# A change to a kernel

A Trainium2 kernel in raw Bass. Each change is traced through the code before it is run; then its result is given, and at the end why.

## The inputs

From the reference program:

~~~python
D_MODEL = 1024
BATCH = 1
SEQ = 512
DEPTH = 1
N_GROUPS = 4
GROUP_WIDTH = D_MODEL // N_GROUPS
HEAD_DIM = 64
GROUP_HEADS = GROUP_WIDTH // HEAD_DIM
CONV_CH = GROUP_WIDTH
CONV_WIDTH = 3
NSA_HEADS = GROUP_HEADS
CMP_LEN = 32
CMP_STRIDE = 16
SLC_LEN = 64
N_SLC = 16
WINDOW = 512
CMP_HIDDEN = GROUP_WIDTH
MLA_HEADS = GROUP_HEADS
Q_LORA = 3 * GROUP_WIDTH // 4
KV_LORA = GROUP_WIDTH // 2
NOPE_DIM = HEAD_DIM
ROPE_DIM = HEAD_DIM // 2
V_DIM = HEAD_DIM
ROPE_THETA = 10000.0
SB_HEADS = GROUP_HEADS
N_BUCKETS = 32
MAX_DISTANCE = 128
D_FF = 4 * D_MODEL
Q_BLOCK = 128
EPS = 1e-6
A_SIZES = [CONV_CH] * 3
NSA_SIZES = [NSA_HEADS * HEAD_DIM] + [HEAD_DIM] * 6 + [3 * NSA_HEADS]
MLA_SIZES = [Q_LORA, KV_LORA, ROPE_DIM]
SB_SIZES = [SB_HEADS * HEAD_DIM] * 3
IN_SIZES = A_SIZES + NSA_SIZES + MLA_SIZES + SB_SIZES
IN_COLS = sum(IN_SIZES)
f32 = jnp.float32
DEPTH_2 = 2
N_MIXERS = 2
CONV_WIDTH_2 = 31
HGRN_HEADS = 8
HGRN_DK = D_MODEL // HGRN_HEADS
CHUNK = 64
def setup_inputs(seed=0):
    out = dict(first_inputs(seed))
    for name, value in second_inputs(seed + 1).items():
        if name != "x":
            out[name + "_2"] = value
    return out
def setup_inputs(seed=0):
    import zlib
    import numpy as np
    out = dict(_drawn_inputs(seed))
    spreads = {}
    factors = {'conv_b': 6.911,
     'nsa_q_norm': 8.0,
     'nsa_k_norm': 8.0,
     'mla_q_a_norm': 7.399,
     'mla_kv_norm': 5.377,
     'mla_q_norm': 8.0,
     'mla_k_norm': 7.435,
     'out_norm_w': 3.776,
     'norm2_w': 3.689,
     'norm1_g_2': 6.578,
     'norm2_g_2': 9.257,
     'ada_b_2': 4.506,
     'conv_dw_b_2': 64.0,
     'conv_ln_g_2': 64.0,
     'conv_ln_b_2': 200.0,
     'hgrn_lb_logits_2': 8.0,
     'hgrn_gn_g_2': 26.929}
    for name, (base, spread) in spreads.items():
        noise = np.random.default_rng([zlib.crc32(name.encode()), seed]).standard_normal(out[name].shape)
        drawn = base * np.exp(spread * noise) if base else spread * noise
        out[name] = __import__('jax').numpy.asarray(drawn.astype(out[name].dtype))
    for name, factor in factors.items():
        out[name] = (out[name] * factor).astype(out[name].dtype)
    return out
~~~

## The kernel

This version passes the check below. Parts that the changes do not touch are left out, as marked.

~~~python
import math
from contextlib import ExitStack
import numpy as np
import concourse.bass as bass
from concourse import mybir
F32 = mybir.dt.float32
F32R = mybir.dt.float32r
I32 = mybir.dt.int32
BF16 = mybir.dt.bfloat16
ALU = mybir.AluOpType
ACT = mybir.ActivationFunctionType
AXX = mybir.AxisListType.X
S = 512
D = 1024
KC = 8
# ... lines 16 to 21 left out
NSPLIT = 2
# ... lines 23 to 34 left out
COFF = {}
# ... lines 36 to 39 left out
NCON = _o
# ... lines 41 to 69 left out
def interleave(*tasks):
    live = [[list(steps), n, 0] for steps, n in tasks]
    out = []
    while live:
        x = min(live, key=lambda v: (v[2] + 1) / v[1])
        x[2] += 1
        if x[0]:
            out += x[0].pop(0)
        else:
            live.remove(x)
    return out
def wide(v, *dims):
    return bass.AP(v.tensor, v.offset, [list(v.ap[0])] + [list(d) for d in dims])
class Engine:
# ... lines 84 to 86 left out
    def wait_ge(self, sem, value):
        if value > self.met.get(id(sem), 0):
            self.e.wait_ge(sem, value)
            self.met[id(sem)] = value
# ... lines 91 to 96 left out
    def load_table(self, func):
        want = TABLES.get(func)
        if want and self.table != want:
            self.table = want
            self.e.preload_act_table_set(want)
    def act(self, out, in_, func, **kw):
        self.load_table(func)
        return self.e.activation(out, in_, func, **kw)
class Names:
    pass
class Banks:
# ... lines 108 to 112 left out
        self.mm = 0
    def claim(self, key, b, readers=1, told=True):
        assert key not in self.of
        before = self.emptied[b]
        self.used[b] += told
        self.emptied[b] += readers
        self.of[key] = (b, self.used[b], self.emptied[b])
        return b, before
# ... lines 121 to 125 left out
    def full(self, key):
        b, n, _ = self.of[key]
        return self.full_[b], n
    def evac(self, key):
        b, _, n = self.of[key]
        return self.evac_[b], n
# ... lines 132 to 137 left out
def chunk(c, parts=4):
    return [[("w", c, q, parts)] for q in range(parts)]
def jobs(lo, hi):
    out = []
    for k in range(lo, hi + 3):
        turn = []
# ... lines 144 to 159 left out
    for at, step in more:
        turns[at].append(step)
    return turns
def mix_steps():
# ... lines 164 to 171 left out
    two = chunk(6) + chunk(7) + chunk(8) + chunk(9)
    two = behind(two, *((h + 2, ("rev", h)) for h in range(4)), *((h + 3, ("reve", h)) for h in range(4)), (8, ("t8add",)))
# ... lines 174 to 191 left out
    early, late = four + passes[:-9], passes[-9:]
# ... lines 193 to 196 left out
class Job:
    def __init__(self, k):
        self.k = k
        self.s, self.p, self.u = k % 2, k % 3, k % 4
        self.kind = "mla" if k < 16 else "sb" if k < 32 else "nsa"
# ... lines 202 to 204 left out
        self.h = r % 4
        self.n = 128 * (self.i + 1)
# ... lines 207 to 241 stand in the diff
NU = {"mix": 0, "ffn": 1, "conv": 2, "m0": 3, "hgrn": 4, "m1": 5, "final": 6}
HH = {n: 8 * i for i, n in enumerate(("mix", "wout", "ffn", "conv", "cout", "m0", "hgrn", "hout", "m1"))}
HL = {"mix": 0, "wout": 8, "ffn": 10, "conv": 18, "cout": 26, "m0": 34, "hgrn": 42, "hout": 50, "m1": 58}
HH_OUT = {c: n for n, c in enumerate(OUT_ORDER)}
FIRST = {"ffn": ("ffn1", 0), "conv": ("cin", 0), "m0": ("m01", 0), "hgrn": ("hin", 0), "m1": ("m11", 0)}
# ... lines 247 to 250 left out
def allocate(nc, ctx, a):
    P = Program()
    P.nc, P.a = nc, a
    def sb(name, shape, dt=F32, where=ctx):
        return where.enter_context(nc.sbuf_tensor(name, shape, dt))
    def sem(name):
        return ctx.enter_context(nc.semaphore(name))
    P.PS = [ctx.enter_context(nc.psum_tensor(f"ps{i}", [128, 512], F32)) for i in range(8)]
    P.own = {n: sem("own_" + n) for n in ("pe", "act", "dve", "sp")}
    Z = P.Z = Names()
    Z.full, Z.evac = [sem(f"full{b}") for b in range(8)], [sem(f"evac{b}") for b in range(8)]
    P.banks = Banks(Z.full, Z.evac)
    Z.x, Z.con, Z.mla, Z.ns, Z.oh, Z.sc, Z.sc2, Z.mask = (sem(n) for n in (
        "x_in", "con_in", "mla_in", "ns_in", "oh_in", "scr_out", "scr_in", "mask_in"))
    Z.cond_in = [sem(f"cond_in{i}") for i in range(2)]
    Z.ring = [sem(f"ring{i}") for i in range(NRAW)]
    Z.out = sem("stored")
    Z.whi, Z.wlo, Z.ada, Z.mod, Z.cw1, Z.cond = (sem(n) for n in (
        "w_hi", "w_lo", "ada_col", "mod", "cw1_used", "cond"))
    Z.sq, Z.acc, Z.rs, Z.xn, Z.hh, Z.hl = (sem(n) for n in ("sq", "acc", "rs", "xn", "hh", "hl"))
    Z.sqr, Z.fh, Z.fl = (sem(n) for n in ("hid", "hid_hi", "hid_lo"))
    (Z.kr, Z.sqm, Z.bsum, Z.inv, Z.lat, Z.rot, Z.qr, Z.rq, Z.sb, Z.kk, Z.t8, Z.zeros, Z.bl, Z.pa, Z.pd, Z.lg, Z.hs,
     Z.kc, Z.cl, Z.ce, Z.cp, Z.yasq, Z.yan, Z.gr, Z.yn, Z.gate) = (sem("m_" + n) for n in (
        "kr", "sqm", "bsum", "inv", "lat", "rot", "qr", "rq", "sb", "kk", "t8", "zeros", "bl", "pa", "pd", "lg", "hs",
        "kc", "cl", "ce", "cp", "yasq", "yan", "gr", "yn", "gate"))
# ... lines 276 to 283 stand in the diff
    P.hl = sb("hl", [128, KC, S], F32R)
    P.raw = [sb(f"raw{i}", [128, KC, QC]) for i in range(NRAW)]
    P.WH = [sb(f"wh{i}", [128, KC, QC], F32R) for i in range(NSPLIT)]
    P.WL = [sb(f"wl{i}", [128, KC, QC], F32R) for i in range(NSPLIT)]
    P.vec = sb("vec", [128, NVEC])
    P.con = sb("con", [128, 384])
    P.epst = sb("epst", [128, 1])
    P.mod = sb("mod", [128, 96])
    P.ag = sb("ag", [128, 32])
    P.R = sb("R", [128, S])
    P.ident, P.ones, P.bd = P.con[:, 0:128], P.con[:, 128:256], P.con[:, 256:384]
    P.sq = [sb(f"nrm_sq{i}", [128, S]) for i in range(2)]
    P.acc = sb("nrm_acc", [128, S])
    M = P.M = Names()
    with ExitStack() as ph:
        M.y = sb("my", [128, 4, 768], where=ph)
        M.vtok = sb("mvt", [128, 4, 384], where=ph)
        M.vml = sb("mvm", [128, 4, 256], where=ph)
        M.L = [sb(f"mL{i}", [128, S], where=ph) for i in range(2)]
        M.P = [sb(f"mP{i}", [128, S], where=ph) for i in range(2)] + [P.acc]
        M.PT = [sb(f"mPT{i}", [128, S], where=ph) for i in range(2)]
        M.st1 = sb("mst", [128, 16], where=ph)
        M.tA, M.tB = P.sq
        M.sqT = [sb(f"msq{i}", [128, S], where=ph) for i in range(2)]
        M.skT = [sb(f"msk{i}", [128, S], where=ph) for i in range(2)]
        M.T8 = sb("mT8", [128, 4, S], where=ph)
        M.qn = [sb(f"mqn{i}", [128, S], where=ph) for i in range(2)]
        M.ks = sb("mks", [128, S], where=ph)
        M.kw = sb("mkw", [128, S], where=ph)
        M.kc2 = [sb(f"mkc{i}", [128, S], where=ph) for i in range(2)]
        M.G = sb("mG", [128, 4, 12], where=ph)
        M.rel = sb("mrel", [32, 4], where=ph)
        M.cw2 = sb("mcw2", [128, 2, 2, 64], where=ph)
        M.vcz = sb("mvcz", [128, 4, 64], where=ph)
        M.hd = sb("mhd", [128, 2, 2, 32], where=ph)
        M.kcT = sb("mkcT", [128, 32], where=ph)
        M.sc = sb("msc", [128, 4, 16], where=ph)
        M.ms = sb("mms", [128, 128], where=ph)
        M.mc = sb("mmc", [128, S], where=ph)
        M.qh = sb("mqh", [128, 4, S], where=ph)
        M.kh = sb("mkh", [128, 4, S], where=ph)
        M.rq = sb("mrq", [128, 2, 16], where=ph)
        M.g96 = sb("mg96", [128, 1], where=ph)
        X = P.xT
        M.cs = X[:, 0:2, :].rearrange("p a b -> p (a b)")
        M.cos, M.sin = M.cs[:, 0:S], M.cs[:, S:2 * S]
        M.wq = X[:, 2:4, :]
        M.wkv = X[:, 4, :]
        M.cq = [X[:, 5, :], X[:, 6, :]]
        M.kv = X[:, 7, :]
        Xf = X[:, 0:3, :].rearrange("p a b -> p (a b)")
        M.C = [Xf[:, 0:S + 1], Xf[:, S + 1:2 * S + 2]]
        M.SQ = [M.tA, M.P[0], M.P[1], M.L[1]]
        M.kraw = M.L[0]
        M.rot = M.PT
        M.stage = M.sqT[0]
        M.junk = M.tB[:, 0:256]
        M.yf = M.y[:, :, :].rearrange("p a b -> p (a b)")
        M.oh = [M.yf[0:32, 512:1024], M.yf[0:32, 1536:1664]]
        M.rev = M.yf[:, 2304:2432]
        M.t8 = M.T8[0:4, 0:2, :].rearrange("p a b -> p (a b)")
        qf = M.qh[:, :, :].rearrange("p a b -> p (a b)")
        kf = M.kh[:, :, :].rearrange("p a b -> p (a b)")
        M.bl = [qf[:, 496 * x:496 * x + 496].rearrange("p (a b) -> p a b", a=16) for x in range(2)]
        M.PcT = qf[:, 992:1504]
        M.Lc, M.Ok, M.Pc = (kf[:, 512 * x:512 * x + 512].rearrange("p (a b) -> p a b", a=16) for x in range(3))
        M.hid = kf[0:31, 512:768]
        M.va, M.vb = kf[:, 1536:2048], qf[:, 1504:2018]
        M.ya = M.kc2
    P.scr = nc.dram_tensor("scr", [4, 640], F32).ap()
    P.F = {}
# ... lines 355 to 375 left out
    H = P.H = Names()
    with ExitStack() as ph:
        H.y = sb("hy", [128, 8, S], where=ph)
        H.msk = sb("hmsk", [128, 7, 128], I32, ph)
        H.W = [sb(f"hW{i}", [128, 4, S], where=ph) for i in range(2)]
        H.WB = sb("hWB", [128, 2, S], where=ph)
# ... lines 382 to 391 stand in the diff
        H.omlb = sb("homlb", [128, 8], where=ph)
    P.slabs = slab_list()
    P.index = {s: n for n, s in enumerate(P.slabs)}
    P.split_order = [n for n, s in enumerate(P.slabs) if s[0] in SPLIT_KINDS]
    P.split_pos = {n: p for p, n in enumerate(P.split_order)}
    P.spent = {}
    P.early = {name: P.split_pos[P.index[slab]] + 1 for name, slab in FIRST.items()}
    P.cw1_spent = {}
    return P
def V(P, name, i=0, n=1, p=128):
# ... lines 402 to 409 left out
def pieces(P, p, part=None):
# ... lines 411 to 414 left out
def diag(x):
# ... lines 416 to 432 left out
def pe_project(pe, P, key, slab, m, need, xh=None, xl=None, M=128, order=range(KC), bank=None, parts=1):
    Z, PS = P.Z, P.PS
    p = P.split_pos[P.index[slab]]
    xh = xh or (lambda k: P.hh[:, k, :])
    xl = xl or (lambda k: P.hl[:, k, :])
    b, before = P.banks.claim_mm(key) if bank is None else P.banks.claim(key, bank)
    wh, wl = P.WH[p % NSPLIT], P.WL[p % NSPLIT]
    c = slice(128 * m, 128 * m + M)
    out = PS[b][0:M, :]
    pe.wait_ge(Z.evac[b], before)
    pe.wait_ge(Z.wlo, p + 1)
    n = len(order)
    for i, k in enumerate(order):
        for w in need(k):
            pe.wait_ge(*w)
        pe.e.matmul(out, wh[:, k, c], xh(k), start=i == 0, stop=False)
        pe.e.matmul(out, wh[:, k, c], xl(k), start=False, stop=False)
        t = pe.e.matmul(out, wl[:, k, c], xh(k), start=False, stop=i == n - 1)
        if i == n - 1:
            t.then_inc(Z.full[b], 1)
            P.spent[p] = P.banks.full(key)
        elif (i + 1) % (n // parts) == 0:
            yield
    yield
def pe_whole(*args, **kw):
    for _ in pe_project(*args, **kw):
        pass
def pe_pair(a, b):
    for _ in zip(a, b):
        pass
def pe_row_sum(pe, P, name):
    Z, n = P.Z, NU[name] + 1
    b, before = P.banks.claim_mm(("row", name))
# ... lines 466 to 470 left out
    if name in FIRST:
        b, before = P.banks.claim(("idle", name), 7, readers=0, told=False)
        pe.wait_ge(Z.evac[b], before)
        for _ in range(6):
            pe.e.matmul(P.PS[b][:, 0:384], P.ones, P.con[:, :], start=True, stop=True)
def normed(P, name):
    return lambda k: [(P.Z.hl, HL[name] + k + 1)]
def pe_out(pe, P, name, need, begun=()):
# ... lines 479 to 487 left out
    Z, F, f = P.Z, P.F[name], 32 * ("ffn", "m0", "m1").index(name)
# ... lines 489 to 498 left out
def pe_mix(pe, P):
    Z, M, PS, banks = P.Z, P.M, P.PS, P.banks
    mm, tr = pe.e.matmul, pe.e.transpose
    ident, ones = P.ident, P.ones
    live = {}
    def take(key, b, readers=1, told=True):
        _, before = banks.claim(key, b, readers=readers, told=told)
        pe.wait_ge(Z.evac[b], before)
        return PS[b], b
    def take_mm(key):
        b, before = banks.claim_mm(key)
# ... lines 510 to 514 left out
    for step in MIX_STEPS:
        kind = step[0]
        if kind == "w":
            c, q, parts = step[1:]
# ... lines 519 to 522 left out
        elif kind == "lsum":
            o, _ = take("cq", 6, told=False)
# ... lines 525 to 528 left out
            o, _ = take("kv", 7, told=False)
# ... lines 530 to 552 left out
        elif kind == "nsum":
            u = "n" + str(step[1])
            o, _ = take(u, 5 + step[1], told=False)
            x = squares(u)
            mm(o[:, :], P.bd, x[:, :], start=True, stop=True).then_inc(Z.bsum, 1)
        elif kind == "ksum":
            u = "k" + str(step[1])
            o, _ = take(u, 2 + step[1], told=False)
# ... lines 561 to 571 left out
        elif kind == "tok":
# ... lines 573 to 575 left out
            pe.wait_ge(*banks.evac(("w", c)))
            for j in range(4):
                t = tr(o[:, j * p:(j + 1) * p], src[0:p, j * 128:(j + 1) * 128], ident[0:p, 0:p])
            t.then_inc(Z.full[b], 1)
        elif kind == "bias":
            pe.wait_ge(Z.ns, 48)
            pe.wait_ge(Z.oh, 48)
            for x, n in enumerate((512, 128)):
                o, b = take(("bias", x), 2 + x)
                mm(o[0:4, 0:n], M.rel[:, :], M.oh[x], start=True, stop=True).then_inc(Z.full[b], 1)
        elif kind == "rev":
            o, b = take(step, 7)
            pe.wait_ge(Z.sc2, 16)
            mm(o[:, :], M.rev, M.T8[:, step[1], :], start=True, stop=True).then_inc(Z.full[b], 1)
        elif kind == "qk":
            J = JOBS[step[1]]
            hp = slice(64 * (J.h % 2), 64 * (J.h % 2) + 64)
# ... lines 593 to 613 left out
        elif kind == "av":
            J = JOBS[step[1]]
            o, _ = take(step, 6)
# ... lines 617 to 646 left out
        elif kind == "cmpt":
            x = step[1]
            o, _ = take(step, 7)
# ... lines 650 to 665 left out
        elif kind == "kcs":
            o, _ = take("kcsum", 7, told=False)
# ... lines 668 to 724 left out
def pe_conv(pe, P):
    Z, C, PS, banks = P.Z, P.C, P.PS, P.banks
    mm = pe.e.matmul
# ... lines 728 to 731 left out
    for j in range(KC):
# ... lines 733 to 735 left out
        b, before = banks.claim(("tap", j), 4 + i)
# ... lines 737 to 744 left out
    _, before = banks.claim("mean", 2)
    pe.wait_ge(Z.evac[2], before)
    pe.wait_ge(Z.ysum, 6)
    mm(PS[2][:, :], P.ones, P.acc[:, :], start=True, stop=False)
    pe.wait_ge(*banks.evac(("tap", 7)))
    mm(PS[2][:, :], P.ones, C.y[:, 7, :], start=False, stop=True).then_inc(Z.full[2], 1)
    _, before = banks.claim("var", 3, told=False)
    pe.wait_ge(Z.evac[3], before)
    for j in range(KC):
        pe.wait_ge(Z.var_sq, j + 1)
        mm(PS[3][:, :], P.ones, C.sg[j % 2][:, :], start=j == 0, stop=j == 7).then_inc(Z.var, 1)
# ... lines 756 to 762 stand in the diff
        nonlocal lvl
        lvl += 1
        return 2 + (lvl - 1) % 2
    for step in HGRN_STEPS:
# ... lines 767 to 783 stand in the diff
            pe.wait_ge(Z.evac[b], before)
            pe.wait_ge(Z.ds, h + 1)
            for j in range(4):
                s = slice(j * 128, (j + 1) * 128)
                t = mm(PS[b][:, s], H.kk[:, s], H.qs[h % 2][:, s], start=True, stop=True)
            t.then_inc(Z.full[b], 1)
        elif kind == "lv":
            h, l = step[1:]
            w = level_arrays(H, h, l)
            b, before = banks.claim(step, level_bank())
            pe.wait_ge(Z.evac[b], before)
# ... lines 795 to 801 left out
        elif kind == "x128":
            h, w = step[1], level_arrays(H, step[1], 7)
            b, before = banks.claim(step, level_bank())
# ... lines 805 to 810 left out
        elif kind == "x256":
            h, w = step[1], level_arrays(H, step[1], 8)
            for d in range(2):
                b, before = banks.claim(("x256", h, d), 6 - d)
                q0 = 256 * (1 - d)
                pe.wait_ge(Z.evac[b], before)
                pe.wait_ge(Z.up, 8 * h + 8)
                pe.wait_ge(Z.sw, 8 * h + 8)
                for x in range(2):
                    j = 2 * d + x
                    t = mm(PS[b][:, x * 256:(x + 1) * 256], w[:, K1, j * 128:(j + 1) * 128], w[:, Q1, q0:q0 + 256],
                           start=True, stop=True)
                t.then_inc(Z.full[b], 1)
        elif kind == "pv":
            h = step[1]
            _, before = banks.claim(step, 5)
            pe.wait_ge(Z.evac[5], before)
# ... lines 828 to 842 stand in the diff
                _, before = banks.claim(("ns", h // 4), 7, told=False)
                pe.wait_ge(Z.evac[7], before)
            pe.wait_ge(Z.os, h + 1)
            mm(PS[7][32 * g:32 * g + 32, :], P.ones[:, 0:32], H.tmp[:, :], start=True, stop=True).then_inc(Z.ns, 1)
        elif kind == "sc":
            h, g = step[1], step[1] % 4
            _, before = banks.claim(step, 6)
            pe.wait_ge(Z.evac[6], before)
# ... lines 851 to 853 left out
        elif kind == "hout":
            begun = [pe_project(pe, P, ("hout", c), ("hout", c // 2), c % 2, normed(P, "hout"), parts=8, bank=b)
# ... lines 856 to 875 left out
def act_split(act, P, p, part=None):
    if p >= len(P.split_order):
        return
    Z, n = P.Z, P.split_order[p]
# ... lines 880 to 884 left out
def act_slab(act, P, slab, part=None):
    p = P.split_pos[P.index[slab]] + 1
    if p not in P.early.values():
        act_split(act, P, p, part)
def act_copy(act, P, key, dst, part=slice(0, 128), cols=slice(0, 512)):
# ... lines 890 to 892 left out
def act_rsqrt(act, P, b, p, n, cols=slice(0, 512)):
# ... lines 894 to 898 left out
    Z, n = P.Z, NU[name]
# ... lines 900 to 914 left out
def act_rsqrt_of(act, P, key, p, n, cols=slice(0, 512)):
    P.ln_evac = P.banks.evac(key)[1]
    act_rsqrt(act, P, P.banks.bank(key), p, n, cols)
def act_norm(act, P, name, shift=None):
    Z = P.Z
# ... lines 920 to 937 left out
    Z, F, f = P.Z, P.F[name], 32 * ("ffn", "m0", "m1").index(name)
# ... lines 939 to 967 left out
        act.did(act.act(o, o, ACT.Ln, scale=1.0 / n, bias=P.epst[0:p, :]))
# ... lines 969 to 972 left out
def act_mix(act, P):
    Z, M, PS, banks = P.Z, P.M, P.PS, P.banks
# ... lines 975 to 980 left out
    for step in MIX_STEPS:
        kind = step[0]
        if kind == "w":
            c, q, parts = step[1:]
# ... lines 985 to 1201 left out
def act_conv(act, P):
    Z, C, PS, banks = P.Z, P.C, P.PS, P.banks
    def gate(j):
# ... lines 1205 to 1231 left out
def act_swap(act, P, h, l):
    Z, H, B = P.Z, P.H, 2 ** l
    if l:
        act.wait_ge(Z.up, 8 * h + l)
        act.wait_ge(*P.banks.full(("lv", h, l - 1)))
    else:
        act.wait_ge(Z.w, 2 * h + 2)
        if h:
            act.wait_ge(*P.banks.full(("x128", h - 1)))
    dst, src = level_arrays(H, h, l + 1)[:, 0:2, :], H.W[h % 2][:, K2:Q2 + 1, :]
    run = [[S, 2], [4 * B, 128 // B], [1, 2 * B]]
    act.act(wide(dst[:, 0, B:B + 1], *run), wide(src[:, 0, B:B + 1], *run), ACT.Copy).then_inc(Z.sw, 1)
def act_hgrn(act, P):
    Z, H, PS, banks = P.Z, P.H, P.PS, P.banks
    act.wait_ge(Z.lbd, 1)
    act.act(H.lb[:, :], H.lb[:, :], ACT.Sigmoid).then_inc(Z.lb, 1)
    for step in HGRN_STEPS:
# ... lines 1249 to 1257 stand in the diff
            b = banks.bank(key)
            act.wait_ge(*banks.full(key))
            if w == 0:
                if h >= 2:
                    act.wait_ge(*banks.full(("x256", h - 2, 1)))
                act.act(H.qs[i][:, :], PS[b][:, :], ACT.Sigmoid).then_inc(Z.qsig, 1)
            elif w in (1, 2):
                act.act(H.F[i][:, w - 1, :], PS[b][:, :], ACT.Sigmoid).then_inc(Z.f, 1)
# ... lines 1266 to 1285 stand in the diff
            if h:
                act.wait_ge(*banks.full(("pv", h - 1)))
            b = banks.bank(step)
            act.act(diag(H.AT), PS[b][:, :].rearrange("p (j t) -> p j t", j=4), ACT.Copy).then_inc(Z.evac[b], 1)
        elif kind == "lv":
            act_swap(act, P, *step[1:])
        elif kind == "x128":
# ... lines 1293 to 1295 left out
            act.act(wide(H.AT[:, 0, 128:129], [2 * S + 256, 2], [S - 128, 2], [1, 128]),
                    PS[b][:, :].rearrange("p (a x t) -> p a x t", a=2, x=2), ACT.Copy).then_inc(Z.evac[b], 1)
        elif kind == "x256":
            for d in range(2):
# ... lines 1300 to 1302 left out
                act.act(H.AT[:, 2 * d:2 * d + 2, q0:q0 + 256], PS[b][:, :].rearrange("p (x t) -> p x t", x=2),
                        ACT.Copy).then_inc(Z.evac[b], 1)
        elif kind == "pv":
            h = step[1]
            act.wait_ge(*banks.full(step))
            if h:
# ... lines 1309 to 1317 stand in the diff
            if n == 3:
                act.wait_ge(*banks.full(("sc", 3)))
# ... lines 1320 to 1326 stand in the diff
                act.wait_ge(Z.y7, 1)
            else:
                act.wait_ge(*banks.evac(("sc", h)))
            act.act(P.hh[:, h, :], H.y[:, h, :], ACT.Copy).then_inc(Z.hh, 1)
    act.load_table(ACT.Ln)
# ... lines 1332 to 1339 left out
    Z = P.Z
# ... lines 1341 to 1362 left out
def dve_split(dve, P, p, part=None):
    if p >= len(P.split_order):
        return
    Z, n = P.Z, P.split_order[p]
# ... lines 1367 to 1372 left out
def dve_slab(dve, P, slab, part=None):
    p = P.split_pos[P.index[slab]] + 1
    if p not in P.early.values():
        dve_split(dve, P, p, part)
def dve_sum_squares(dve, P, name, c):
    Z, n = P.Z, NU[name]
# ... lines 1379 to 1382 left out
def dve_norm(dve, P, name, gain, shift=None):
    Z, n = P.Z, NU[name]
# ... lines 1385 to 1412 left out
def dve_out(dve, P, name, after, gate=None):
# ... lines 1414 to 1418 left out
def dve_ffn(dve, P, name, after, gate=None):
    Z, F, f = P.Z, P.F[name], 32 * ("ffn", "m0", "m1").index(name)
# ... lines 1421 to 1459 left out
        for w, (gname, sc) in enumerate((("g1", 8), ("g2", 32))):
# ... lines 1461 to 1465 left out
def dve_mix(dve, P):
    Z, M, PS, banks = P.Z, P.M, P.PS, P.banks
# ... lines 1468 to 1472 left out
    for step in MIX_STEPS:
        kind = step[0]
        if kind == "w":
            c, q, parts = step[1:]
# ... lines 1477 to 1531 left out
        elif kind == "qk":
# ... lines 1533 to 1539 left out
            if J.soft:
# ... lines 1541 to 1554 left out
                if J.kind == "mla":
                    dve.wait_ge(*banks.evac(step))
                    dve.wait_ge(*banks.evac("rq"))
                    tt(low, low, M.rq[:, 0, 4 * J.h + J.i:4 * J.h + J.i + 1], ALU.mult).then_inc(Z.sb, 1)
            else:
                dve.wait_ge(Z.ns, 48)
                tt(PS[b][:, n - 128:n], PS[b][:, n - 128:n], M.ms[:, :], ALU.add).then_inc(Z.lg, 1)
        elif kind == "scan":
            J = JOBS[step[1]]
            n = J.n
            C, p = M.C[J.s], M.P[J.p][:, 0:n]
# ... lines 1566 to 1704 left out
def dve_conv(dve, P):
    Z, C, PS, banks = P.Z, P.C, P.PS, P.banks
# ... lines 1707 to 1709 left out
    def gate(j):
# ... lines 1711 to 1754 left out
    for j in range(KC + 1):
        if j < KC:
            tt(C.y[:, j, :], C.y[:, j, :], P.R[:, :], ALU.mult).then_inc(Z.yr, 1)
        if j:
            dve.wait_ge(Z.hh, HH["cout"] + j)
            tt(P.hl[:, j - 1, :], C.pr[(j - 1) % 2][:, :], P.hh[:, j - 1, :].bitcast(F32),
               ALU.subtract).then_inc(Z.hl, 1)
    dve_out(dve, P, "cout", "m0", lambda c: mcol(P, 0, 2, c))
def dve_hgrn(dve, P):
    Z, H, PS, banks = P.Z, P.H, P.PS, P.banks
    tt, ts, stt = dve.e.tensor_tensor, dve.e.tensor_scalar, dve.e.scalar_tensor_tensor
    dve.e.tensor_tensor(H.lb[:, :], V(P, "lb", 8, 8), V(P, "lb", 0, 8), ALU.subtract).then_inc(Z.lbd, 1)
    dve.wait_ge(Z.lb, 1)
    dve.did(ts(H.omlb[:, :], H.lb[:, :], -1.0, 1.0, ALU.mult, ALU.add))
    def step_up(h, l):
        B, n = 2 ** l, S >> l
        w, now, new = H.W[h % 2], level_arrays(H, h, l), level_arrays(H, h, l + 1)
        off = S - (S >> (l - 1)) if l else 0
        f = H.T[:, :, off:off + n] if l else H.F[h % 2][:, :, :]
# ... lines 1774 to 1781 stand in the diff
        if l < 7:
            dve.wait_ge(Z.sw, 8 * h + l + 1)
            tt(inner(w[:, K2, :], B), inner(now[:, K1, :], B), totals(f, n, 0, 1, 3, 0, B), ALU.mult)
            t = tt(inner(w[:, Q2, :], B), inner(now[:, Q1, :], B), totals(f, n, 0, 0, 3, 1, B), ALU.mult)
        t.then_inc(Z.up, 1)
        if l < 7:
            tv = f.rearrange("p d (n two) -> p d n two", two=2)
            to = off + n if l else 0
            dve.did(tt(H.T[:, :, to:to + n // 2], tv[:, :, :, 0], tv[:, :, :, 1], ALU.mult))
    def place(h, l):
        b = banks.bank(("lv", h, l))
        dve.wait_ge(*banks.full(("lv", h, l)))
        dve.wait_ge(*banks.evac(("diag", h)))
        dve.wait_ge(Z.mask, 16)
        if l:
            dve.wait_ge(*banks.evac(("lv", h, l - 1)))
        dve.e.copy_predicated(diag(H.AT), wide(H.msk[:, l, :], [0, 4], [1, 128]),
                              PS[b][:, :].rearrange("p (j t) -> p j t", j=4)).then_inc(Z.evac[b], 1)
    for step in HGRN_STEPS:
# ... lines 1801 to 1809 stand in the diff
            b = banks.bank(key)
            if w == 0:
                dve.wait_ge(Z.qsig, h + 1)
                tt(H.qs[i][:, :], H.qs[i][:, :], PS[b][:, :], ALU.mult).then_inc(Z.evac[b], 1)
            elif w in (1, 2):
# ... lines 1815 to 1824 left out
                   ALU.mult).then_inc(Z.w, 1)
                if w == 2:
# ... lines 1827 to 1833 stand in the diff
            h, l = step[1:]
            step_up(h, l)
            if l:
                place(h, l - 1)
# ... lines 1838 to 1847 stand in the diff
            else:
                dve.wait_ge(Z.rs, RS["y7"])
                stt(y, PS[5][:, :], V(P, "gn", h), P.R[:, :], ALU.mult, ALU.mult).then_inc(Z.evac[5], 1)
                dve.wait_ge(*banks.evac(("pv", 7)))
                tt(y, y, H.sg[i][:, :], ALU.mult).then_inc(Z.y7, 1)
        elif kind == "sc":
# ... lines 1854 to 1856 left out
            dve.wait_ge(*banks.evac(("pv", h)))
# ... lines 1858 to 1867 left out
    Z = P.Z
# ... lines 1869 to 1889 left out
def sync_program(e, P):
    sp = Engine(e, P.own["sp"])
    Z, M, C, H, a, banks = P.Z, P.M, P.C, P.H, P.a, P.banks
    dma = sp.e.dma_start
# ... lines 1894 to 1903 left out
        kind, i = P.slabs[n]
        dma(P.raw[n % NRAW][:, :, :], a[kind][i]).then_inc(Z.ring[n % NRAW], 16)
    def shifts(j):
# ... lines 1907 to 1910 left out
        for g in range(4):
            for s in range(4):
                dma(C.u4[i][32 * s:32 * s + 32, g, :],
                    C.u[i][32 * g:32 * g + 32, s:s + S + 4 * NG - 4]).then_inc(Z.u4[i], 16)
    def con(name, n):
        return a["con"][:, COFF[name]:COFF[name] + n]
    dma(P.con[:, :], a["con"][:, 0:384]).then_inc(Z.con, 16)
    dma(P.vec[:, :], a["vec"]).then_inc(Z.con, 16)
    for c in range(KC):
        dma(P.xT[:, c, :], a["xT"][c]).then_inc(Z.x, 16)
    for n in range(NRAW):
        slab(n)
    dma(M.ms[:, :], con("ms", 128)).then_inc(Z.ns, 16)
    dma(M.rel[:, :], a["rel"]).then_inc(Z.ns, 16)
    dma(M.cw2[:, :, :, :], a["cw2"]).then_inc(Z.ns, 16)
    dma(M.rev, con("rev", 128)).then_inc(Z.oh, 16)
    dma(M.oh[0], a["con"][0:32, COFF["oh"]:COFF["oh"] + 512]).then_inc(Z.oh, 16)
    dma(M.oh[1], a["con"][0:32, COFF["oh"] + 512:COFF["oh"] + 640]).then_inc(Z.oh, 16)
    dma(M.mc[:, 384:512], con("mc", 128)).then_inc(Z.mla, 16)
    sp.wait_ge(Z.xn, 8)
    dma(M.cs, con("cos", 2 * S)).then_inc(Z.mla, 16)
    dma(M.wq, a["wq"]).then_inc(Z.mla, 16)
    dma(M.wkv, a["wkv"]).then_inc(Z.mla, 16)
    for n in range(NRAW, len(P.slabs)):
        if P.slabs[n - NRAW] == ("win", 10):
            sp.wait_ge(Z.pd, 16)
            for c in range(KC):
                dma(P.xT[:, c, :], a["xT"][c]).then_inc(Z.x, 16)
# ... lines 1939 to 1963 left out
def build(nc, a):
    with ExitStack() as ctx:
        P = allocate(nc, ctx, a)
        block = ctx.enter_context(nc.Block())
        @block.tensor
        def _(e):
            tensor_program(e, P)
        @block.scalar
        def _(e):
            scalar_program(e, P)
        @block.vector
        def _(e):
            vector_program(e, P)
        @block.sync
        def _(e):
            sync_program(e, P)
def _cols(w, c):
    r = w.shape[0] // 1024
    return np.ascontiguousarray(
        w.reshape(r, 8, 128, c, 256).transpose(0, 3, 2, 1, 4).reshape(r * c, 128, 8, 256))
# ... lines 1984 to 1988 left out
def constants():
    con = np.zeros((128, NCON), np.float32)
# ... lines 1991 to 1998 left out
    con[:, COFF["cos"]:COFF["cos"] + 512] = np.tile(np.cos(ang), (8, 1))
    con[:, COFF["sin"]:COFF["sin"] + 512] = np.tile(np.concatenate([-np.sin(ang), np.sin(ang)]), (4, 1))
# ... lines 2001 to 2008 left out
def lay(x):
# ... lines 2010 to 2014 left out
    ab, ac, au, nq, kc, vc, ks, vs, kw, vw, ng, cq, ckv, kr, sq, sk, sv = (
        w[:, o[i]:o[i + 1]] for i in range(17))
    sw = np.concatenate([kr[:, 16:], kr[:, :16]], 1)
# ... lines 2018 to 2026 left out
    f["ffn1"] = _cols(g["ffn_w1"][0], 16)
    f["ffn2"] = _cols(g["ffn_w2"][0], 4)
    f["m01"] = _cols(g["mlp_w1_2"][0], 16)
    f["m02"] = _cols(g["mlp_w2_2"][0], 4)
    f["m11"] = _cols(g["mlp_w1_2"][1], 16)
    f["m12"] = _cols(g["mlp_w2_2"][1], 4)
    ci = g["conv_w_in_2"][0].reshape(1024, 2, 8, 128).transpose(0, 2, 1, 3).reshape(1024, 2048)
# ... lines 2034 to 2040 stand in the diff
    f["c"] = np.ascontiguousarray(g["c_2"])
    vec = np.zeros((128, NVEC), np.float32)
    def put(name, v, i=0):
        vec[:v.shape[0], VOFF[name] + i:VOFF[name] + i + v.shape[1]] = v
    def cols(v):
        return v.reshape(-1, 128).T
# ... lines 2047 to 2099 left out
~~~

## The check

Each version is built for the chip and then run in the instruction-level simulator with its race detector on. The run must end, and the outputs must be finite and agree with the reference within bounds. A version can fail by a data race, a semaphore race, a deadlock, NaN or inf, wrong values, a read of memory that it has not written, or a refusal by the build. The simulator fills memory that was never written with NaN and refuses most reads of bytes that still belong to an earlier tile. The race detector takes semaphore waits and drains, with what follows from them, as order. Queue order serves between TensorE's matmuls and transposes, except in the row-tile case below; on another engine it does not order a compute instruction's write after an earlier compute instruction's read, whatever the distance. It also counts as data races, when nothing orders them, two engines on one PSUM bank and 32-partition quadrant, reads included; two matmuls from different row tiles of one tiling mode into one bank and quadrant; and two Pool instructions in which different Q7 cores both read or both write the same 16 partitions, the cores being counted from each operand's start partition. A wait on an engine's compute instruction covers its earlier compute instructions. Most reads of SBUF or PSUM bytes last written under another tensor's name are refused, padding included.

## Change 1, to the kernel above

~~~diff
--- before.py
+++ after.py
@@ -207,35 +207,34 @@
         self.soft = self.kind != "sb"
 JOBS = [Job(k) for k in range(64)]
 def hgrn_steps():
-    def project(h):
-        return [[("h", h, w, q)] for w in range(5) for q in range(8)]
-    def attend(h):
-        return ([[("diag", h)]] + [[("lv", h, l)] for l in range(7)] +
-                [[("x128", h)], [("x256", h)], [("pv", h)]])
-    early = []
-    for h in range(7):
-        turn = [("scs", 3)] if h == 0 else [("sc", h + 3)] if h < 4 else []
-        early += [turn + [("part", h), ("ho", 0, h), ("ho", 1, h)], [("ho", 2, h), ("ho", 3, h)]]
-    early[0].insert(0, ("hout",))
-    scales = [[("scs", 4)]] + [[("sc", h)] for h in range(4)]
-    def merged(h):
-        turns, steps, held = project(h + 1), [], []
-        for step, n in ((("diag", h), 0), (("lv", h, 0), 4), (("lv", h, 1), 4), (("lv", h, 2), 4), (("lv", h, 3), 4),
-                        (("lv", h, 4), 4), (("lv", h, 5), 4), (("lv", h, 6), 4), (("x128", h), 4), (("x256", h), 3),
-                        (("pv", h), 2), (("ns", h), 3)):
-            steps.append([step] + held)
+    def project(h, *which):
+        return [[("h", h, w, q)] for w in which for q in range(8)]
+    def scores(h):
+        return [("diag", h)] + [("lv", h, l) for l in range(7)] + [("x128", h), ("x256", h), ("pv", h)]
+    def merged(h, more):
+        turns, steps, held = project(h, 3) + project(h + 1, 0, 1, 2), [], [("g", h, 2)]
+        for step, n in zip([None] + scores(h) + [("ns", h)], (4, 1, 4, 3, 3, 3, 3, 3, 3, 2, 2, 1, 0)):
+            steps.append(([step] if step else []) + held)
             held = []
             for _ in range(n):
                 steps.append(turns.pop(0))
                 _, g, w, q = steps[-1][0]
-                if q == 7:
+                if q == 7 and (g, w) != (h + 1, 2):
                     held = [("g", g, w)]
-        return steps + [held]
-    out = [x for turns in zip(project(0)[0:8], project(0)[8:16]) for t in turns for x in t] + [("g", 0, 0), ("g", 0, 1)]
-    out += [x for w in range(2, 5) for t in project(0)[8 * w:8 * w + 8] + [[("g", 0, w)]] for x in t]
+        return interleave((steps, len(steps)), *([(more, 8)] if more else []))
+    out = [("v", 0, 0), ("v", 0, 1), ("v", 1, 0), ("v", 1, 1)]
+    out += [x for w in range(3) for t in project(0, w) + [[("g", 0, w)] if w < 2 else []] for x in t]
     for h in range(7):
-        out += interleave((merged(h), 52), *([(scales, 8)] if h == 4 else []))
-    return out + interleave((attend(7), 13), (early, 17)) + [("part", 7)]
+        out += merged(h, [[("scs", 4)]] + [[("sc", g)] for g in range(4)] if h == 4 else [])
+    begun = [[("ho", c, h), ("ho", c + 1, h)] for h in range(7) for c in (0, 2)]
+    parts = [[("part", h)] for h in range(4)] + [[("sc", h), ("part", h)] for h in range(4, 7)]
+    last = scores(7)
+    gate = [x for t in project(7, 3) for x in t]
+    out += gate[:4] + [("g", 7, 2)] + last[:1] + gate[4:] + [("g", 7, 3), ("hout",), ("scs", 3)] + last[1:2]
+    out += parts[0] + parts[1] + last[2:3] + begun[0] + parts[2] + begun[1] + last[3:4] + begun[2] + parts[3] + begun[3]
+    out += last[4:5] + begun[4] + parts[4] + last[5:6] + begun[5] + parts[5] + last[6:7] + begun[6] + parts[6]
+    out += last[7:8] + begun[7] + last[8:9] + begun[8] + last[9:10] + begun[9] + last[10:11] + begun[10]
+    return out + [("y7",)] + [x for t in begun[11:] for x in t] + [("part", 7)]
 HGRN_STEPS = hgrn_steps()
 RS = {n: i + 1 for i, n in enumerate((
     "mix", "ffn", "conv", "var", "m0", "hgrn", "sc0", "sc4", "y7", "m1", "final"))}
@@ -276,8 +275,8 @@
     (Z.dg, Z.y, Z.ysum, Z.yc, Z.var_sq, Z.var, Z.yr, Z.ys, Z.taps) = (sem("c_" + n) for n in (
         "dg", "y", "ysum", "yc", "var_sq", "var", "yr", "ys", "taps_in"))
     Z.u4 = [sem(f"c_shifts_in{i}") for i in range(2)]
-    (Z.qsig, Z.f, Z.w, Z.gsig, Z.ds, Z.up, Z.os, Z.ns, Z.y7, Z.lbd, Z.lb, Z.sw) = (sem("h_" + n) for n in (
-        "qsig", "f", "w", "gsig", "ds", "up", "os", "ns", "y7", "lbd", "lb", "sw"))
+    (Z.vw, Z.qsig, Z.f, Z.w, Z.gsig, Z.ds, Z.up, Z.os, Z.ns, Z.y7, Z.lbd, Z.lb, Z.sw) = (sem("h_" + n) for n in (
+        "values_half", "qsig", "f", "w", "gsig", "ds", "up", "os", "ns", "y7", "lbd", "lb", "sw"))
     Z.xo, Z.eps = sem("x_out"), sem("eps")
     P.xT = sb("xT", [128, KC, S])
     P.hh = sb("hh", [128, KC, S], F32R)
@@ -382,10 +381,8 @@
         H.F = [sb(f"hF{i}", [128, 2, S], where=ph) for i in range(2)]
         H.T = sb("hT", [128, 2, S], where=ph)
         H.qs = [sb(f"hq{i}", [128, S], where=ph) for i in range(2)]
-        H.vt = [sb(f"hv{i}", [128, 4, 128], where=ph) for i in range(2)]
         H.sg = [sb(f"hs{i}", [128, S], where=ph) for i in range(2)]
         H.tmp = sb("htmp", [128, S], where=ph)
-        H.tv = sb("htv", [128, S], where=ph)
         H.kk = sb("hkk", [128, S], where=ph)
         H.AT = sb("hA", [128, 4, S], where=ph)
         H.lb = sb("hlb", [128, 8], where=ph)
@@ -756,7 +753,7 @@
     pe_out(pe, P, "cout", normed(P, "cout"))
 def pe_hgrn(pe, P):
     Z, H, PS, banks = P.Z, P.H, P.PS, P.banks
-    mm, tr = pe.e.matmul, pe.e.transpose
+    mm = pe.e.matmul
     live = {}
     lvl = 0
     def level_bank():
@@ -767,17 +764,34 @@
         kind = step[0]
         if kind == "h":
             h, w, q = step[1:]
-            c = 5 * h + w
+            c = 4 * h + w
             if q == 0:
-                live[c] = pe_project(pe, P, ("h", h, w), ("hin", c // 2), c % 2, normed(P, "hgrn"), parts=8)
+                live[c] = pe_project(pe, P, ("h", h, w), ("hin", 4 + c // 2), c % 2, normed(P, "hgrn"), parts=8)
             next(live[c])
-            if w == 3 and q == 7:
-                _, before = banks.claim(("vT", h), 4)
-                pe.wait_ge(Z.evac[4], before)
-                pe.wait_ge(*banks.evac(("h", h, 3)))
+        elif kind == "v":
+            x, half = step[1:]
+            p = P.split_pos[P.index[("hin", 2 * x + half)]]
+            wh, wl = (w[p % NSPLIT][:, :, :].rearrange("p (k two) c -> p k (two c)", two=2) for w in (P.WH, P.WL))
+            if half == 0:
                 for j in range(4):
-                    t = tr(PS[4][:, j * 128:(j + 1) * 128], H.tv[:, j * 128:(j + 1) * 128], P.ident)
-                t.then_inc(Z.full[4], 1)
+                    _, before = banks.claim(("v", x, j), 2 + j)
+                    pe.wait_ge(Z.evac[2 + j], before)
+            pe.wait_ge(Z.wlo, p + 1)
+            for i, j in [(i, j) for i in range(4) for j in range(4)] if half == 0 else \
+                    [(i, j) for j in range(4) for i in range(4)]:
+                k, tok = 4 * half + i, slice(128 * j, 128 * j + 128)
+                for w in normed(P, "hgrn")(k):
+                    pe.wait_ge(*w)
+                mm(PS[2 + j][:, :], P.hh[:, k, tok], wh[:, i, :], start=k == 0, stop=False)
+                mm(PS[2 + j][:, :], P.hl[:, k, tok], wh[:, i, :], start=False, stop=False)
+                t = mm(PS[2 + j][:, :], P.hh[:, k, tok], wl[:, i, :], start=False, stop=k == 7)
+                if k == 7:
+                    t.then_inc(Z.full[2 + j], 1)
+            if half == 0:
+                t.then_inc(Z.vw, 1)
+                P.spent[p] = (Z.vw, x + 1)
+            else:
+                P.spent[p] = banks.full(("v", x, 3))
         elif kind == "diag":
             h = step[1]
             b, before = banks.claim(step, level_bank())
@@ -828,15 +842,15 @@
             pe.wait_ge(*banks.evac(("lv", h, 6)))
             pe.wait_ge(*banks.evac(("x256", h, 0)))
             pe.wait_ge(*banks.evac(("x256", h, 1)))
-            pe.wait_ge(*banks.evac(("vT", h)))
+            pe.wait_ge(*banks.evac(("v", h // 4, 3)))
             for j in range(4):
-                t = mm(PS[5][:, :], H.vt[h % 2][:, j, :], H.AT[:, j, :], start=j == 0, stop=j == 3)
+                t = mm(PS[5][:, :], H.y[:, h, 128 * j:128 * j + 128], H.AT[:, j, :], start=j == 0, stop=j == 3)
             t.then_inc(Z.full[5], 1)
-            if h == 7:
-                _, before = banks.claim("y7", 6)
-                pe.wait_ge(Z.evac[6], before)
-                pe.wait_ge(Z.os, 8)
-                mm(PS[6][:, :], P.ones, H.tmp[:, :], start=True, stop=True).then_inc(Z.full[6], 1)
+        elif kind == "y7":
+            _, before = banks.claim("y7", 6)
+            pe.wait_ge(Z.evac[6], before)
+            pe.wait_ge(Z.os, 8)
+            mm(PS[6][:, :], P.ones, H.tmp[:, :], start=True, stop=True).then_inc(Z.full[6], 1)
         elif kind == "ns":
             h, g = step[1], step[1] % 4
             if g == 0:
@@ -1249,9 +1263,9 @@
         kind = step[0]
         if kind == "h":
             h, w, q = step[1:]
-            i, c = h % 2, 5 * h + w
+            i, c = h % 2, 4 * h + w
             if q == 0 and c % 2 == 0:
-                act_slab(act, P, ("hin", c // 2))
+                act_slab(act, P, ("hin", 4 + c // 2))
             if q < 7:
                 continue
             key = ("h", h, w)
@@ -1266,20 +1280,20 @@
                 k = by_side(H.W[i], K1, K2) if w == 1 else by_side(H.W[i], K2, K1)
                 act.act(k, even_odd(PS[b][:, :]), ACT.Sigmoid,
                         scale=-1.0).then_inc(Z.evac[b], 1)
-            elif w == 3:
-                if h:
-                    act.wait_ge(*banks.full(("vT", h - 1)))
-                act.act(H.tv[:, :], PS[b][:, :], ACT.Copy).then_inc(Z.evac[b], 1)
-                act.wait_ge(*banks.full(("vT", h)))
-                if h >= 2:
-                    act.wait_ge(*banks.full(("pv", h - 2)))
-                act.act(H.vt[i][:, :, :], PS[4][:, :].rearrange("p (j d) -> p j d", j=4), ACT.Copy).then_inc(Z.evac[4], 1)
             else:
                 if h >= 2:
                     act.wait_ge(*banks.evac(("pv", h - 2)))
                 act.act(H.sg[i][:, :], PS[b][:, :], ACT.Sigmoid).then_inc(Z.gsig, 1)
                 if h == 7:
                     act.load_table(ACT.Ln)
+        elif kind == "v":
+            x, half = step[1:]
+            act_slab(act, P, ("hin", 2 * x + half))
+            if half:
+                for j in range(4):
+                    act.wait_ge(*banks.full(("v", x, j)))
+                    act.act(H.y[:, 4 * x:4 * x + 4, 128 * j:128 * j + 128],
+                            PS[2 + j][:, :].rearrange("p (h d) -> p h d", h=4), ACT.Copy).then_inc(Z.evac[2 + j], 1)
         elif kind == "diag":
             h = step[1]
             act.wait_ge(*banks.full(step))
@@ -1309,9 +1323,11 @@
                 act.wait_ge(Z.ns, h)
             act.act(H.tmp[:, :], PS[5][:, :], ACT.Square).then_inc(Z.os, 1)
             if h == 7:
-                act.wait_ge(*banks.full("y7"))
-                act.wait_ge(*banks.full(("sc", 6)))
-                act_rsqrt_of(act, P, "y7", 128, 128)
+                act.load_table(ACT.Ln)
+        elif kind == "y7":
+            act.wait_ge(*banks.full("y7"))
+            act.wait_ge(*banks.full(("sc", 6)))
+            act_rsqrt_of(act, P, "y7", 128, 128)
         elif kind == "scs":
             n = step[1]
             act.wait_ge(Z.ns, 4 if n == 4 else 7)
@@ -1320,7 +1336,7 @@
             act_rsqrt_of(act, P, ("ns", 0 if n == 4 else 1), 32 * n, 128)
         elif kind == "hout":
             act_slab(act, P, ("hout", 0))
-            act.wait_ge(*banks.full(("h", 7, 4)))
+            act.wait_ge(*banks.full(("h", 7, 3)))
         elif kind == "part":
             h = step[1]
             if h == 7:
@@ -1774,8 +1790,10 @@
         if l:
             dve.wait_ge(Z.up, 8 * h + l)
             dve.wait_ge(*banks.full(("lv", h, l - 1)))
-        elif h:
-            dve.wait_ge(*banks.full(("x128", h - 1)))
+        else:
+            dve.wait_ge(Z.w, 2 * h + 2)
+            if h:
+                dve.wait_ge(*banks.full(("x128", h - 1)))
         dve.settle()
         tt(outer(new[:, K1, :], B), outer(now[:, K1, :], B), totals(f, n, 1, 0, 1, 1, B), ALU.mult)
         t = tt(outer(new[:, Q1, :], B), outer(now[:, Q1, :], B), totals(f, n, 1, 1, 1, 0, B), ALU.mult)
@@ -1801,9 +1819,11 @@
         kind = step[0]
         if kind == "h":
             h, w, q = step[1:]
-            c = 5 * h + w
+            c = 4 * h + w
             if q == 3:
-                dve_slab(dve, P, ("hin", c // 2), c % 2)
+                dve_slab(dve, P, ("hin", 4 + c // 2), c % 2)
+        elif kind == "v":
+            dve_slab(dve, P, ("hin", 2 * step[1] + step[2]))
         elif kind == "g":
             h, w = step[1:]
             i, key = h % 2, ("h", h, w)
@@ -1827,7 +1847,7 @@
                     if h:
                         dve.wait_ge(*banks.full(("diag", h - 1)))
                     tt(H.kk[:, :], W[:, K1, :], W[:, K2, :], ALU.add).then_inc(Z.ds, 1)
-            elif w == 4:
+            elif w == 3:
                 dve.wait_ge(Z.gsig, h + 1)
                 tt(H.sg[i][:, :], H.sg[i][:, :], PS[b][:, :], ALU.mult).then_inc(Z.evac[b], 1)
         elif kind == "lv":
@@ -1838,10 +1858,11 @@
         elif kind == "x128":
             step_up(step[1], 7)
             place(step[1], 6)
-        elif kind == "ns" or step == ("pv", 7):
-            h, i = step[1], step[1] % 2
+        elif kind in ("ns", "y7"):
+            h = 7 if kind == "y7" else step[1]
+            i = h % 2
             y = H.y[:, h, :]
-            dve.wait_ge(*banks.evac(("h", h, 4)))
+            dve.wait_ge(*banks.evac(("h", h, 3)))
             if h < 7:
                 dve.wait_ge(Z.os, h + 1)
                 stt(y, PS[5][:, :], V(P, "gn", h), H.sg[i][:, :], ALU.mult, ALU.mult).then_inc(Z.evac[5], 1)
@@ -2034,7 +2055,9 @@
     f["cin"] = _cols(ci, 8)
     f["cout"] = _cols(g["conv_w_out_2"][0], 4)
     hi = g["hgrn_w_in_2"][0].reshape(1024, 5, 8, 128).transpose(0, 2, 1, 3).reshape(1024, 5120)
-    f["hin"] = _cols(hi, 20)
+    hi = hi.reshape(1024, 8, 5, 128)
+    hv = hi[:, :, 3].reshape(2, 4, 128, 2, 512).transpose(3, 0, 2, 1, 4).reshape(4, 128, 8, 256)
+    f["hin"] = np.concatenate([hv, _cols(np.ascontiguousarray(hi[:, :, [0, 1, 2, 4]]).reshape(1024, 4096), 16)])
     f["hout"] = _cols(g["hgrn_w_out_2"][0], 4)
     ada = g["ada_w_2"].transpose(0, 2, 1).reshape(48, 2, 128, 1024).transpose(0, 2, 1, 3)
     f["ada"] = np.ascontiguousarray(ada.reshape(48, 128, 8, 256))
~~~

### Trace

1. Hunks in order.
 - `hgrn_steps`: new order, four projections per head (`w` 0..3), four `v` steps, a `y7` step, `g(h,2)` moved into the next `merged`.
 - Semaphores: `Z.vw` added.
 - Buffers: `H.vt`, `H.tv` removed.
 - PE: `c = 4*h+w`; `v` steps on banks 2 to 5; the `vT` transpose removed; `pv` takes `H.y` as stationary; `y7` is its own step on bank 6.
 - ACT: slab index `4 + c//2`; `v` evacuates into `H.y`; the old `w == 3` branch is gone; `y7` split off; `hout` waits on `("h",7,3)`.
 - DVE: `Z.w` wait in `step_up`; slab calls; `g` with `w == 3`; `ns`/`y7`.
 - Host: `f["hin"]` repacked as 4 + 16 slabs.

2. Does the `merged` count fit? `scores(h)` has 11 entries; with `None` and `ns` that is 13, against 13 numbers. Their sum is 4+1+4+3·6+2+2+1+0 = 32, and the turns are 8+24 = 32. Running totals are 4, 5, 9, 12, 15, 18, 21, 24, 27, 29, 31, 32, 32. Turn 8 falls in lv0's group, so `g(h,3)` joins lv1. Turn 16 falls in lv3's group, so `g(h+1,0)` joins lv4. Turn 24 falls in lv5's group, so `g(h+1,1)` joins lv6. Turn 32 is `(h+1,2,7)`, excluded, and `g(h+1,2)` opens the next `merged`. Every `g` occurs once, and for head 7 both `g(7,2)` and `g(7,3)` are in the tail.

3. Host layout. `hi[:, :, 3]` is (1024, 8, 128), reshaped to (half, i, p, x, 512) and transposed to (x, half, p, i, 512). Slab `2x+half` holds row `512*half + 128*i + p`. The kernel's view `"p (k two) c -> p k (two c)"` of [8,256] is [4,512], and `k = 4*half + i` matches. The other 16 slabs have column block `4h+w` in order, read as `("hin", 4 + c//2)`, `c % 2`. Total 20, as before.

4. Value product. Output of `mm(PS[2+j], P.hh[:, k, tok], wh[:, i, :])` is token × (4 heads × 128), 512 columns, one 2 KiB bank. `start=k == 0` occurs once per bank and `stop=k == 7` once per bank. The half-0 loop interleaves four groups, but in four different banks, so no `first_mm` clears another's bits. Both operands are F32R.

5. Is the slab hand-over free of a cycle? `FIRST["hgrn"]` makes the position of `hin` 1 early, so `v(0,0)` splits nothing. `v(0,1)` splits `hin` 2 into `hin` 0's slot, with `spent` = (`Z.vw`, 1), raised by the last half-0 matmul. ACT makes this split before evacuating, and PE reaches `vw` 1 without needing those evacuations. `v(1,0)` splits `hin` 3 after `full(("v",0,3))`. `v(1,1)` splits `hin` 4 after `vw` 2, which needs only the x=0 evacuations and `hin` 2. The split at `(0,0,0)` takes `hin` 5 after `full(("v",1,3))`. All edges point to earlier steps. In half 0 `t` has one increment, since `k == 7` does not occur there. The split bodies are left out.

6. Partial DVE splits: c=0 and c=1 split `hin` 5, c=2 at `(0,2,3)` and c=3 at `(0,3,3)` split `hin` 6. PE needs `hin` 6 at c=4, later in `merged(0)`. Last, c=30/31 split `hout` 0, the second part at `(7,3,3)` in `gate[:4]`, ahead of any `ho`.

7. Banks 2 to 5: x=0 claims wait for prior evacuations, and x=1 claims wait for ACT's. `diag` and levels claim 2/3 afterwards; `x256` claims 6 and 5. ACT reads a bank only after its `full`, and PE returns only after `evac`. No two engines meet in a bank.

8. Who writes `H.y` before `pv` reads it? ACT writes `H.y[:, 4*x:4*x+4, 128*j:...]` from (h d), so `H.y[:, h, 128j:128j+128]` is token block j × d, exactly the former `vt[:, j, :]`. PE waits `evac(("v", h // 4, 3))`, the last of ACT's four evacuations, and that wait covers the earlier three.

9. Could `H.y` values be overwritten too soon? `ns(h)` writes `H.y[:, h, :]` after `Z.os` h+1, which ACT raises after `full(("pv",h))`, so PE's read has ended. For head 7, `RS["y7"]` follows `full("y7")`, which follows `os` 8. `sc(0..3)` run in `merged(4)` and concern heads 0 to 3; values of 4 to 7 are elsewhere.

10. Do the bytes of `H.y` still have an earlier phase's reader at the earlier first write? ACT waits on `full(("v",0,0))`. PE issued that after all `hl` of the norm, which come after the m0 output. PE matmuls complete in program order by the Trainium skill's TensorE page, so the m0 reads are over. Removing 6 KiB shifts later `H` buffers; `H.lb`'s first write follows the same norm on DVE.

11. Same-engine RAW on DVE. `g(h,2)` now sits close before `lv(h,0)`, and the Trainium skill's VectorE page says DRAIN does not make such a read safe. The added `dve.wait_ge(Z.w, 2 * h + 2)` closes it: `g(h,1)` and `g(h,2)` each add one. `kk` is rewritten after `full(("diag", h-1))`, and PE's `diag` waits `ds` h+1.

12. Removed `vT` waits: they guarded `tv`, `vt` and bank 4; `tv` and `vt` have no remaining use, and bank 4 is now claimed by the `v` steps, which wait on its `evac`. Does anything else lean on them, such as ACT's `H.F[i]` write? ACT at `(h,1,7)` stands after `lv(h-1,5)`, where it waited `up` ≥ 8(h-1)+5, so DVE is past every read of head h-2's F.

13. `sg[i]`: written at `(h,3,7)` after `evac(("pv", h-2))`, the DVE instruction in `ns(h-2)` that reads it. For even h=2 that is `ns(0)`, earlier in order. The last Sigmoid is `(7,3,7)`, before `load_table(ACT.Ln)` matters.

14. Tail: `part` overwrites `P.hh`, still an input of `(7,3)`. ACT waits `full(("h", 7, 3))` at `hout`, before `part(0)`, and the value matmuls are earlier on PE. `hl` is rewritten by DVE; those lines are left out. `ho` for head k always follows `part(k)`: `begun[2]` (k=1) after `parts[1]`, `begun[4]` (k=2) after `parts[2]`, `begun[10]` (k=5) after `parts[5]`. Each generator gets 7 calls before `part(7)`.

15. Bank 6 claims in the tail: `sc(4..6)`, `x256(7,0)`, then `y7`, with matching ACT and DVE orders. ACT keeps `full(("sc", 6))` before rewriting `P.R`. The `hout` bank list is left out, but its claims still follow `scs(3)` and both head-7 `g` steps.

16. In `merged(4)`, `more` (5 items at rate 8) ends well inside 45 groups, so `scs(4)` frees bank 7 before `ns(4)` claims it. No cycle.

17. Nothing found leads to a fault. The riskiest new access is `H.y` serving as both value store and output; it is closed by `Z.os` after `full(("pv", h))` and by the `evac(("v", h // 4, 3))` wait. The residue is in unseen waits that the reordering might disturb. The forecast is a pass.

Verdict before the run: it passes the check (chance of passing: 80 in 100).

### Result

The version failed with a data race.

~~~text
PsumBankConflict: PSUM bank conflict (core 0): PE WRITE(ps7) and the earlier Activation READ(ps7) both use PSUM bank 7, partitions 96-127, and nothing orders them: the earlier instruction is Activation instruction #743 and engine PE is only synchronized with Activation instructions through #740.
Prior Instruction I-11072 : ACT Activation out=[dt.float32@R_set:[[512, 128], [1, 512]]] in=[dt.float32@ps7_set:[[512, 128], [1, 512]], dt.float32@epst_set:[[1, 128], [1, 1]], 0.0078125, 0] func=ActivationFunctionType.Ln  update:S[evac7]++1
Current Instruction I-6886 :  PE Matmult wait:S[h_os]>=4 out=[dt.float32@ps7_set+49152:[[512, 32], [1, 512]]] in=[dt.float32@htmp_set:[[512, 128], [1, 512]], dt.float32@con_set+128:[[384, 128], [1, 32]]] start_tensor_calc=True stop_tensor_calc=True tile_size=(128, 32) tile_position=(0, 96)  update:S[h_ns]++1
~~~

## Trying a fix

PE's `ns` matmul of head 3 (`h_os` >= 4, partitions 96-127) is unordered with Activation #743, the 128-partition Ln of `scs(4)`; PE knows Activation only through #740. `allocate` binds `Z.ns` twice, first to `ns_in`, then to `h_ns`. The three mix DMAs therefore add 48 to `h_ns`, so the waits for 4, 7 and `h` hold too early. Formerly `scs(4)` came after `diag(4)`, whose `full` wait covered `ns(3)`. The new `interleave` puts it after five of 45 groups, `g(4,2)` and `h(4,3,0..3)`, before `diag(4)`. A repair must make the wait count only `ns` matmuls. Moving the step would leave the count vacuous, so the HGRN semaphore gets its own name, also at the `pv` and `scs(3)` waits.

~~~diff
--- before.py
+++ after.py
@@ -276,5 +276,5 @@
         "dg", "y", "ysum", "yc", "var_sq", "var", "yr", "ys", "taps_in"))
     Z.u4 = [sem(f"c_shifts_in{i}") for i in range(2)]
-    (Z.vw, Z.qsig, Z.f, Z.w, Z.gsig, Z.ds, Z.up, Z.os, Z.ns, Z.y7, Z.lbd, Z.lb, Z.sw) = (sem("h_" + n) for n in (
+    (Z.vw, Z.qsig, Z.f, Z.w, Z.gsig, Z.ds, Z.up, Z.os, Z.hns, Z.y7, Z.lbd, Z.lb, Z.sw) = (sem("h_" + n) for n in (
         "values_half", "qsig", "f", "w", "gsig", "ds", "up", "os", "ns", "y7", "lbd", "lb", "sw"))
     Z.xo, Z.eps = sem("x_out"), sem("eps")
@@ -858,5 +858,5 @@
                 pe.wait_ge(Z.evac[7], before)
             pe.wait_ge(Z.os, h + 1)
-            mm(PS[7][32 * g:32 * g + 32, :], P.ones[:, 0:32], H.tmp[:, :], start=True, stop=True).then_inc(Z.ns, 1)
+            mm(PS[7][32 * g:32 * g + 32, :], P.ones[:, 0:32], H.tmp[:, :], start=True, stop=True).then_inc(Z.hns, 1)
         elif kind == "sc":
             h, g = step[1], step[1] % 4
@@ -1321,5 +1321,5 @@
             act.wait_ge(*banks.full(step))
             if h:
-                act.wait_ge(Z.ns, h)
+                act.wait_ge(Z.hns, h)
             act.act(H.tmp[:, :], PS[5][:, :], ACT.Square).then_inc(Z.os, 1)
             if h == 7:
@@ -1331,5 +1331,5 @@
         elif kind == "scs":
             n = step[1]
-            act.wait_ge(Z.ns, 4 if n == 4 else 7)
+            act.wait_ge(Z.hns, 4 if n == 4 else 7)
             if n == 3:
                 act.wait_ge(*banks.full(("sc", 3)))
~~~

`Z.hns` starts at zero and rises once per `ns` matmul, so `scs(4)` waits for `ns(3)` and `scs(3)` for `ns(6)`. Those matmuls need only `pv` squares that precede the waits on Activation, so no cycle is seen. The semaphore count is unchanged, since `ns_in` was already allocated; mix waits for 48 now use it. A left-out HGRN use of `Z.ns` or a second fault in the new order remains the risk. Chance of passing: 80 in 100.

The patched version passed the check.

The run confirms that with `h_ns` counting only `ns` matmuls the race is gone and no cycle appears; the patched version was not run on a chip. This cures the fault and gives up only the Ln's early start, which was never allowed. The renamed waits in `pv` and for 7 were not tested alone. The forecast's "need only `pv` squares" is false: `ns(0)` and `ns(4)` also wait on `Z.evac[7]`. Its "must make the wait count only `ns` matmuls" is too strong: with the shared name, thresholds raised by the 48 of the three mix DMAs would also wait for those matmuls. That variant was not run.

## Why change 1 failed

Two engines on one PSUM bank and 32-partition quadrant with nothing ordering them conflict, reads included. The check states this rule, and so does the Trainium skill's PSUM page.

Before the change the wait was just as void, and the `full` waits on `("h", 4, 4)` and `("diag", 4)` did its work. In the new order ACT's last wait on PE before the Ln is `full(("h", 4, 2))`, and PE issues that matmul just before `ns(3)`. A chip is exposed too: the Ln can read head 3's sum too early or collide. How often that happens was not measured.

The trace in hindsight. Step 16 stopped short. Its "`scs(4)` frees bank 7 before `ns(4)` claims it. No cycle." holds, but it looked only at the next claim and never asked what orders the Ln after `ns(3)`. The printed `act.wait_ge(Z.ns, 4 if n == 4 else 7)` was taken as sound without being quoted.

Step 1 reported only "`Z.vw` added", although that hunk prints `Z.ns` in the tuple. The earlier binding and the sync program's three `.then_inc(Z.ns, 16)` are printed too. Working out where `scs(4)` lands would then have exposed the gap.

Step 7's "No two engines meet in a bank" covered banks 2 to 6 only; bank 7 got no such check. Step 17 was wrong in "Nothing found leads to a fault" as a ground for forecasting a pass, and it put the residue in unseen waits, while the void wait was printed. The counts in steps 2, 3, 5 and 6 hold.

To carry over. When a change reorders steps, list for each semaphore wait they rely on all increments that reach that semaphore, and ask whether the threshold can be met without the ones that the wait is meant to count. A name bound twice, as here, is one way in which it can. If it can, find which neighbouring wait really gave the order and whether it still comes first.
